# A change to a kernel

A Trainium2 kernel in raw Bass for eight cores. Each change is traced through the code before it is run; then its result is given, and at the end why.

## The inputs

From the reference program:

~~~python
D_MODEL = 1024
BATCH = 4
SEQ = 4096
DEPTH = 1
HEAD_DIM = 64
HEADS_PER_GROUP = D_MODEL // 128
ATT_GROUPS = ((128, 1), (512, 4), (2048, 16))
N_ATT_GROUPS = len(ATT_GROUPS)
N_ATT_HEADS = N_ATT_GROUPS * HEADS_PER_GROUP
ATT_WIDTH = N_ATT_HEADS * HEAD_DIM
ATT_OUT_WIDTH = HEADS_PER_GROUP * HEAD_DIM
ROT_DIM = HEAD_DIM // 4
ROPE_THETA = 500000.0
Q_BLOCK = 128
POOL_WINDOWS = (2, 4, 8, 16)
POOL_GROUPS = len(POOL_WINDOWS)
POOL_GROUP_WIDTH = D_MODEL // 8
POOL_WIDTH = POOL_GROUPS * POOL_GROUP_WIDTH
IN_WIDTH = 3 * ATT_WIDTH + POOL_WIDTH + 2 * D_MODEL
D_FF = -(-8 * D_MODEL // (3 * 256)) * 256
NORM_EPS = 1e-6
kernel_name = "hybrid_dilated_attn_pool_gated_block"
def setup_inputs(seed: int = 0) -> dict:
    key = jax.random.key(seed)
    ks = jax.random.split(key, 16)
    f32 = jnp.float32
    def dense(k, shape, fan_in):
        return jax.random.normal(k, shape, f32) * (fan_in ** -0.5)
    def gain(k, shape):
        return jnp.ones(shape, f32) + 0.02 * jax.random.normal(k, shape, f32)
    return {
        "x": jax.random.normal(ks[0], (BATCH, SEQ, D_MODEL), f32),
        "norm_mix": gain(ks[1], (DEPTH, D_MODEL)),
        "w_in": dense(ks[2], (DEPTH, D_MODEL, IN_WIDTH), D_MODEL),
        "w_pool_group": dense(ks[3], (DEPTH, POOL_GROUPS, POOL_GROUP_WIDTH, POOL_GROUP_WIDTH), POOL_GROUP_WIDTH),
        "pool_scale": gain(ks[4], (DEPTH, POOL_WIDTH)),
        "w_att_branch": dense(ks[5], (DEPTH, ATT_OUT_WIDTH, D_MODEL), ATT_OUT_WIDTH),
        "w_pool_branch": dense(ks[6], (DEPTH, POOL_WIDTH, D_MODEL), POOL_WIDTH),
        "w_out": dense(ks[7], (DEPTH, D_MODEL, D_MODEL), D_MODEL),
        "norm_ffn": gain(ks[8], (DEPTH, D_MODEL)),
        "w_ffn_gate": dense(ks[9], (DEPTH, D_MODEL, D_FF), D_MODEL),
        "w_ffn_up": dense(ks[10], (DEPTH, D_MODEL, D_FF), D_MODEL),
        "w_ffn_down": dense(ks[11], (DEPTH, D_FF, D_MODEL), D_FF),
        "norm_final": gain(ks[12], (D_MODEL,)),
    }
~~~

## The kernel

This version passes the check below. Parts that the changes do not touch are left out, as marked.

~~~python
import numpy as np
import concourse.bass as bass
import concourse.mybir as mybir
from concourse.bass_utils import run_bass_kernel_spmd
from contextlib import ExitStack
F32 = mybir.dt.float32
BF16 = mybir.dt.bfloat16
ALU = mybir.AluOpType
AF = mybir.ActivationFunctionType
D = 1024
S = 4096
NT = 2048
DFF = 2816
NJ = 22
# ... lines 15 to 18 left out
UT_H, UT_O, ATT = 0, 8192, 16384
CST, MSK, ONE = 20480, 20608, 21120
A0 = 21248
QK_OFF = (A0, A0 + 3744, A0 + 7968)
V_OFF = (A0 + 2112, A0 + 6048, A0 + 11040)
ACC = A0 + 14112
WP = A0 + 18208
PT = A0 + 21280
RP, RPS, RT1, RT2 = A0 + 22816, A0 + 23584, A0 + 24352, A0 + 24736
# ... lines 28 to 34 stand in the diff
WO = (A0 + 3072, A0 + 24352, A0 + 28192, A0 + 28704, A0 + 29216, A0 + 30912, A0 + 31424, MSK)
ACTT, RS2 = 8192, 19456
FT, SQ2 = ACC, A0
WGU = (RING, A0 + 3744, A0 + 5792)
WD = (A0 + 7840, A0 + 28192)
SIL = A0 + 10656
OST = (A0 + 27168, A0 + 27680, A0 + 2048, A0 + 2560)
LQK = (4224, 4608, 6144)
TOFF = (0, 2112, 4416)
PIECES = ((1536, 512), (2048, 512), (2560, 512), (3072, 512), (3584, 512), (1024, 512), (512, 512), (0, 512))
class Tok:
    __slots__ = ("sem", "val")
    def __init__(self, sem, val):
        self.sem, self.val = sem, val
# ... lines 49 to 51 left out
class Prog:
    ENGS = ("pe", "act", "dve", "pool", "sp")
    CE = ("pe", "act", "dve", "pool")
    def __init__(self, nc, es):
        self.nc, self.es = nc, es
        self.ops = {e: [] for e in self.ENGS}
        self.esem = {e: es.enter_context(nc.semaphore("es_" + e)) for e in self.CE}
        self.ecnt = {e: 0 for e in self.CE}
# ... lines 60 to 62 left out
    def dsem(self):
        self.nsem += 1
        return DSem(self.es.enter_context(self.nc.semaphore(f"ds{self.nsem}")))
    def _waits(self, eng, after):
        waits = []
        for t in after:
# ... lines 69 to 74 left out
            waits.append((t.sem, t.val))
        return waits
    def op(self, eng, fn, after=()):
        waits = self._waits(eng, after)
        self.ecnt[eng] += 1
        self.ops[eng].append((waits, fn, (self.esem[eng], 1)))
        return Tok(self.esem[eng], self.ecnt[eng])
    def dma(self, q, out, in_, ds, after=()):
        waits = self._waits(q, after)
        ds.cnt += 16
        self.ops[q].append((waits, lambda e: e.dma_start(out=out, in_=in_), (ds.sem, 16)))
        t = Tok(ds.sem, ds.cnt)
        self.dma_out.append(t)
        return t
    def wait(self, eng, after):
        waits = self._waits(eng, after)
        if waits:
            self.ops[eng].append((waits, None, None))
    def barrier(self):
# ... lines 94 to 97 left out
        toks = [Tok(self.esem[e], self.ecnt[e]) for e in self.CE if self.ecnt[e] > 0] + list(best.values())
        self.dma_out = []
        for e in self.ENGS:
            self.wait(e, toks)
    def emit(self):
        with self.nc.Block() as block:
            for e, deco in (("pe", block.tensor), ("act", block.scalar), ("dve", block.vector),
                            ("pool", block.gpsimd), ("sp", block.sync)):
                ops = self.ops[e]
                def body(eng, ops=ops):
                    for waits, fn, inc in ops:
                        for s, v in waits:
                            eng.wait_ge(s, v)
                        if fn is not None:
                            ins = fn(eng)
                            if inc is not None:
                                ins.then_inc(inc[0], inc[1])
                deco(body)
# ... lines 116 to 132 left out
def build_program():
    nc = bass.Bass("TRN2", target_bir_lowering=False)
    dr = lambda n, s, k="ExternalInput": nc.dram_tensor(n, list(s), F32, kind=k).ap()
    T = dict(
        x=dr("x", [128, 8 * 4096]), w_in=dr("w_in", [128, 8 * 7168]), tab=dr("tab", [128, 7488]), cst=dr("cst", [128, 128]),
        msk=dr("msk", [128, 1024]), wpg=dr("wpg", [128, 512]), wab=dr("wab", [128, 4 * D]), wpb=dr("wpb", [128, 4 * D]),
        wout=dr("wout", [128, 8 * D]), wgu=dr("wgu", [128, 16 * DFF]), wd=dr("wd", [128, 8 * DFF]),
        oT=dr("oT", [D, NT], "ExternalOutput"),
        rin=nc.dram_tensor("rin", [2, 32 * 6144], BF16, kind="Internal").ap(),
        rout=nc.dram_tensor("rout", [2, 32 * 6144], BF16, kind="Internal").ap())
    with ExitStack() as es:
        P = Prog(nc, es)
# ... lines 145 to 147 left out
def _body(nc, es, P, T):
    x, w_in, tab, cst, msk, wpg, wab, wpb, wout, wgu, wd, oT, rin, rout = [
        T[k] for k in ("x", "w_in", "tab", "cst", "msk", "wpg", "wab", "wpb", "wout", "wgu", "wd", "oT", "rin", "rout")]
    nview = [0]
    def at(name, off, n, dt):
        return nc.alloc_sbuf_tensor_at(name, [128, n], dt, offset=BASE + 4 * off)[:, :]
    ps_s = es.enter_context(nc.psum_tensor("ps_s", [128, 1024], F32))
    ps_o = es.enter_context(nc.psum_tensor("ps_o", [128, 1024], F32))
    ps_p = es.enter_context(nc.psum_tensor("ps_p", [128, 2048], F32))
    PSB = [ps_s[:, 0:512], ps_s[:, 512:1024], ps_o[:, 0:512], ps_o[:, 512:1024]] + \
          [ps_p[:, 512 * i:512 * i + 512] for i in range(4)]
    def f32(name, off, n):
        nview[0] += 1
        return at(f"{name}{nview[0]}", off, n, F32)
    def bf(name, off, n):
        nview[0] += 1
        return at(f"{name}{nview[0]}", off, n, BF16)
    def mm(out, lhsT, rhs, start, stop, after=()):
        return P.op("pe", lambda e: e.matmul(out, lhsT=lhsT, rhs=rhs, start=start, stop=stop), after)
    def mmx(out, lhsT, rhs, start, stop, after=()):
        return P.op("pe", lambda e: e.matmul(out, lhsT=lhsT, rhs=rhs, start=start, stop=stop,
                                             skip_group_check=True), after)
    def act(out, in_, func, after=(), **kw):
        return P.op("act", lambda e: e.activation(out=out, in_=in_, func=func, **kw), after)
    def tt(out, in0, in1, op, after=()):
        return P.op("dve", lambda e: e.tensor_tensor(out=out, in0=in0, in1=in1, op=op), after)
    def stt(out, in0, scalar, in1, op0, op1, after=()):
        return P.op("dve", lambda e: e.scalar_tensor_tensor(out=out, in0=in0, scalar=scalar, in1=in1,
                                                            op0=op0, op1=op1), after)
# ... lines 177 to 179 left out
    cstv = at("cst_s", CST, 128, F32)
    mskv = at("msk_s", MSK, 1024, BF16)
    onev = at("one_s", ONE, 128, BF16)
    tabv = at("tab_s", TABO, 7488, BF16)
    wpv = [at(f"wp{i}", o, 3072, BF16).rearrange("p (c n) -> p c n", c=8) for i, o in enumerate((WP, WP + 1536, WP2))]
    t_cst = P.dma("sp", cstv, cst, P.dsem())
    t_one = P.op("dve", lambda e: e.memset(onev, 1.0))
    def tile_of(w, o, c, n):
        return w[:, o:o + c * n].rearrange("p (c n) -> p c n", c=c)
    d_wp = [P.dsem() for _ in range(3)]
    d_tab = [P.dsem() for _ in range(3)]
    t_wp = [P.dma("pool", wpv[u], tile_of(w_in, 3072 * u, 8, 384), d_wp[u]) for u in range(2)]
    t_msk = P.dma("pool", mskv, msk, P.dsem())
    def load_tab(g, after):
        c = slice(TOFF[g], TOFF[g] + LQK[g] // 2)
        return P.dma("pool", tabv[:, c], tab[:, c], d_tab[g], after=after)
    bank_free = [None] * 4
    nbank = [0]
    def take_bank():
        k = nbank[0] % 4
        nbank[0] += 1
        return k, PSB[4 + k]
# ... lines 202 to 212 stand in the diff
    def squares(i):
# ... lines 214 to 221 stand in the diff
        k, ps = take_bank()
        t = None
        for c in range(8):
            t = mm(ps[:, 0:n], onev, u_of(i)[:, c, :], c == 0, c == 7, after=[ts[c], t_one, bank_free[k]])
        r = rsv[i % 2][:, 0:n]
        t_ln = act(r, ps[:, 0:n], AF.Ln, after=[t, t_cst, t_u[i - 2] if i > 1 else None], scale=1.0 / D,
                   bias=cstv[:, 96:97])
        bank_free[k] = t_ln
        t = act(r, r, AF.Exp, after=[t_ln], scale=-0.5)
        for c in range(8):
            t_uc[i][c] = t_u[i] = stt(u_of(i)[:, c, :], piece[i][:, c, :], cstv[:, c:c + 1], r, ALU.mult, ALU.mult,
                                      after=[t])
    qk = [at(f"qk{g}", QK_OFF[g], LQK[g], BF16) for g in range(3)]
    vs = [at(f"v{g}", V_OFF[g], NBLK[g] * 192, BF16).rearrange("p (b k) -> p b k", k=192) for g in range(3)]
    acc = [at(f"acc{e}", ACC + 2048 * e, 2048, F32) for e in range(2)]
# ... lines 237 to 245 stand in the diff
        t_ones[g] = P.op("dve", lambda e: e.memset(vs[g][:, :, 64:128], 1.0), after)
    slot_free = [None] * 3
    t_v = [None] * 12
    t_rope = [None] * 12
    def qk_item(u, wcol, src, col, n, dst, d, i_src=None):
        def emit():
            k, ps = take_bank()
            t = None
            for c in range(8):
                t = mm(ps[:, 0:n], wpv[u % 3][:, c, wcol:wcol + 128], src[:, c, col:col + n], c == 0, c == 7,
                       after=[t_wp[u], bank_free[k], t_uc[i_src][c] if i_src is not None else None])
            bank_free[k] = act(dst, by_residue(ps[:, 0:n], d), AF.Copy, after=[t, slot_free[u % 3]])
        return emit
    def v_item(u, batch, i_src=None):
        g = u % 3
        d = GROUPS[g][1]
        def emit():
            k, ps = take_bank()
            t = None
            for i, (b, src, s0) in enumerate(batch):
                for c in range(8):
                    t = mm(ps[:, i * 128:(i + 1) * 128], src[:, c, s0:s0 + 127 * d + 1:d], wpv[u % 3][:, c, 256:384],
                           c == 0, c == 7, after=[t_wp[u], bank_free[k], t_uc[i_src][c] if i_src is not None else None])
            nb, b0 = len(batch), batch[0][0]
            by = batch[1][0] - b0 if nb > 1 else 1
            outv = vs[g][:, b0:b0 + by * (nb - 1) + 1:by, :].rearrange("p b (h k) -> p b h k", k=64)[:, :, 0:3:2, :]
            inv = ps[:, 0:nb * 128].rearrange("p (b h k) -> p b h k", b=nb, h=2)
            if u < 2:
                t_v[u] = bank_free[k] = P.op("dve", lambda e: e.tensor_copy(out=outv, in_=inv), [t, slot_free[g]])
            else:
                t_v[u] = bank_free[k] = act(outv, inv, AF.Copy, after=[t, slot_free[g]])
        return emit
    d_r = [P.dsem() for _ in range(4)]
    rope_free = [None]
    def rope_gather(u):
# ... lines 281 to 285 left out
        t_q = Tok(P.esem["act"], P.ecnt["act"])
        for e in range(2):
            t = P.dma("sp", rows[16 * e:16 * e + 16, :], qk[g][64 * e:64 * e + 16, :], d_r[0], after=[t_q])
        t2 = P.dma("sp", rp[:, 0:n // 4], fine, d_r[1], after=[t, rope_free[0]])
        for e in range(2):
            for h in range(2):
                o, i = 64 * e + 32 * h, 64 * e + 32 - 32 * h
                t2 = P.dma("sp", rps[o:o + 32, 0:n // 4], fine[i:i + 32, :], d_r[1])
        return t2
    def rope_turn(u, t_in):
# ... lines 296 to 317 stand in the diff
        rope_free[0] = ts
    def v_blocks(g):
        d = GROUPS[g][1]
        blocks = []
        for b in range(16):
            r, qb = divmod(b, 16 // d)
            blocks.append((b, uto, r + 128 * d * qb))
        for r in range(d):
            blocks.append((16 + r, uth, 2048 - 128 * d + r))
# ... lines 327 to 331 left out
    def halo_item(u, m=0, i_src=None):
        g = u % 3
        d = GROUPS[g][1]
        h = 128 * d
        if g == 2:
            return qk_item(u, 128, uth, 512 * m, 512, own_dst(qk[g][:, 4096:6144], d, m), d, i_src)
        return qk_item(u, 128, uth, 2048 - h, h, by_residue_dst(qk[g][:, 4096:4096 + h], d), d, i_src)
# ... lines 339 to 353 left out
    pend = []
# ... lines 355 to 384 left out
    def weighted(item):
        u, s, i, t_m = item
        g = u % 3
        sp = u // 3
        m = s // 2
        tl = None
        for q, (b, pb) in enumerate(step_blocks(g, s)):
            for e in range(2):
                c = 256 * (s % 2) + 128 * q
                o = ps_o[:, 512 * e + c:512 * e + c + 128]
                p0 = 512 * e + 256 * q
                mmx(o, vs[g][:, pb, 64 * e:64 * e + 128], pts[i][:, p0:p0 + 128], s % 2 == 0 and q == 0, False,
                    after=[t_m, t_v[u], t_ones[g], o_free[e]])
                tl = mmx(o, vs[g][:, b, 64 * e:64 * e + 128], pts[i][:, p0 + 128:p0 + 256], False,
                         s % 2 == 1 and q == 1)
        pt_free[i] = tl
        if s == 7:
            slot_free[g] = tl
        if s % 2 == 0:
            return
        for e in range(2):
            po = ps_o[:, 512 * e:512 * e + 512]
            av = chunk_view(acc[e], g, m)
            if g == 0:
                acc_t[e] = o_free[e] = act(av, po, AF.Copy, after=[tl, att_done[m]])
            else:
                acc_t[e] = o_free[e] = tt(av, chunk_cont(po, g), av, ALU.add, after=[tl, acc_t[e]])
        if u % 3 == 2 and m == 3:
            for c in range(4):
                norm_q.append((sp, c))
    def finish(sp, c):
        j = c % 2
        nt = ntm[j]
        cols = slice(512 * c, 512 * c + 512)
        den = [acc[0][64:128, cols], acc[1][0:64, cols]]
        t = None
        for e in range(2):
            t = act(nt[64 * e:64 * e + 64, :], den[e], AF.Ln, after=[acc_t[0], acc_t[1], nt_free[j]])
        t = act(nt, nt, AF.Exp, after=[t], scale=-1.0)
        for e in range(2):
            pr = slice(64 * e, 64 * e + 64)
            att_done[c] = tt(att[pr, sp, cols], acc[e][pr, cols], nt[pr, :], ALU.mult, after=[t])
        nt_free[j] = att_done[c]
# ... lines 428 to 452 stand in the diff
            do_step()
        while pend and pend[0][0] <= u:
            weighted(pend.pop(0))
    def load_wp(u, after=None):
        t_wp.append(P.dma("pool", wpv[u % 3], tile_of(w_in, 3072 * u, 8, 384), d_wp[u % 3],
                          after=[Tok(P.esem["pe"], P.ecnt["pe"]), t_rope[u - 2], t_rope[u - 1]] if after is None else after))
    zw = [at(f"zw{gz}", WP + 512 * gz, 1024, BF16).rearrange("p (c n) -> p c n", c=8) for gz in range(4)]
    wpgv = at("wpgs", WP + 2048, 512, BF16)
    ones_of(0)
    ones_of(1)
    t_ld = [load_piece(i) for i in range(3)]
    b0, b1, b2 = v_blocks(0), v_blocks(1), v_blocks(2)
    sq = [squares(0)]
# ... lines 466 to 476 stand in the diff
        if k == 1:
# ... lines 478 to 484 stand in the diff
        m = i - 1
        todo = [own_item(0, 0, m, i), own_item(0, 1, m, i), own_item(1, 0, m, i), own_item(1, 1, m, i),
                v_item(0, b0[4 * m:4 * m + 4], i), v_item(1, b1[m:16:4], i)]
        for k, item in enumerate(todo):
            run(item, {1: 0, 3: 1}.get(k) if i == 4 else None)
            behind(k, i)
    slot_free[2] = t_u[5]
    ones_of(2, [t_u[5]])
    load_wp(3)
# ... lines 494 to 496 left out
    for k, item in enumerate(far):
# ... lines 498 to 503 left out
    for u in range(3, 12):
        retire(u - 3)
        items, nqk = unit_items(u)
        for k, item in enumerate(items):
            run(item, u if k == nqk - 1 else None)
        if u + 3 < 12:
            load_wp(u + 3)
        if u == 9:
            t_pe = Tok(P.esem["pe"], P.ecnt["pe"])
            t_zw = [P.dma("pool", zw[gz], tile_of(w_in, 36864 + 1024 * gz, 8, 128), P.dsem(), after=[t_pe])
                    for gz in range(3)]
        if u == 10:
            t_pe = Tok(P.esem["pe"], P.ecnt["pe"])
            t_zw.append(P.dma("pool", zw[3], tile_of(w_in, 36864 + 3072, 8, 128), P.dsem(), after=[t_pe]))
# ... lines 518 to 526 stand in the diff
    for gz in range(4):
        for c in range(8):
            t_halo = mm(psh[:, 16 * gz:16 * gz + 16], zw[gz][:, c, :], uth[:, c, 2032:2048], c == 0, c == 7,
                        after=[t_zw[gz], bank_free[kh]])
    halo_tok = [act(zbuf[gz][0][:, 0:16], psh[:, 16 * gz:16 * gz + 16], AF.Copy, after=[t_halo]) for gz in range(4)]
# ... lines 532 to 543 stand in the diff
            z, zn = zbuf[gz][kb], zbuf[gz][1 - kb]
            k, psz = take_bank()
            t = None
            for c in range(8):
                t = mm(psz[:], zw[gz][:, c, :], uto[:, c, cols], c == 0, c == 7, after=[bank_free[k]])
# ... lines 549 to 572 stand in the diff
        k, psp = take_bank()
        pre_free[gz] = mm(psp[:], wpgv[:, gz * 128:(gz + 1) * 128], pre[gz], True, True,
                          after=[t_p, t_wpg, bank_free[k]])
        t_pl[0] = bank_free[k] = act(poolt[gz][:, cols], psp[:], AF.Copy, after=[pre_free[gz], t_it, slot_free[0]],
                                     scale=cstv[:, 24 + gz:25 + gz])
    merged = bf("merged_", MERGED, 8 * 2048).rearrange("p (c t) -> p c t", c=8)
    ring = []
    for i in range(2):
        o = RING + 1536 * i
        ring.append((bf("ga_", o, 1024).rearrange("p (c n) -> p c n", c=8),
                     bf("gp_", o + 512, 1024).rearrange("p (c n) -> p c n", c=8),
                     bf("ab_", o + 1024, 512).rearrange("p (c n) -> p c n", c=4),
                     bf("pb_", o + 1280, 512).rearrange("p (c n) -> p c n", c=4)))
    sig = [[f32("sig_", SIG + (2 * i + k) * 512, 512) for k in range(2)] for i in range(2)]
    m12 = [[f32("m12_", M12 + (2 * i + k) * 512, 512) for k in range(2)] for i in range(2)]
    d_rg = [P.dsem(), P.dsem()]
    t_ring = [None] * 8
    def load_ring(dc, after):
        i = dc % 2
        ga, gp, ab, pb = ring[i]
        P.dma("pool", ga, tile_of(w_in, 40960 + 2048 * dc, 8, 128), d_rg[i], after=after)
# ... lines 594 to 606 stand in the diff
            pool_mm()
    while pend:
        weighted(pend.pop(0))
        if b1_pend:
            pool_mm()
    while b1_pend:
        pool_mm()
    while norm_q:
        finish(*norm_q.pop(0))
    def all_toks():
        return [Tok(P.esem[e], P.ecnt[e]) for e in P.CE]
    t_b1 = all_toks()
    P.wait("sp", t_b1)
# ... lines 620 to 629 stand in the diff
    t_mg = {}
    iters = [(dc, tg) for dc in range(8) for tg in range(4)]
    def gates(it):
        dc, tg = iters[it]
        s = it % 2
        ga, gp = ring[dc % 2][0:2]
        cols = slice(tg * 512, tg * 512 + 512)
        bA, bP = PSB[4 * s], PSB[4 * s + 1]
# ... lines 638 to 644 left out
    def branches(it):
        dc, tg = iters[it]
        s = it % 2
        ab, pb = ring[dc % 2][2:4]
        cols = slice(tg * 512, tg * 512 + 512)
# ... lines 650 to 655 left out
        t_m1 = tt(m12[s][0], bYA[:], sig[s][0], ALU.mult, after=[tYA, pfree[s][0], mfree[s]])
        t_m2 = tt(m12[s][1], bYP[:], sig[s][1], ALU.mult, after=[tYP, pfree[s][1]])
        pfree[s][2], pfree[s][3] = t_m1, t_m2
        sgfree[s] = t_m2
        t_mg[tg] = mfree[s] = tt(merged[:, dc, cols], m12[s][0], m12[s][1], ALU.add, after=[t_m1, t_m2])
    gates(0)
    for it in range(32):
        if it + 1 < 32:
            gates(it + 1)
# ... lines 665 to 670 stand in the diff
    ftv = bf("ftv_", FT, 8 * 1024).rearrange("p (c t) -> p c t", c=8)
    wguv = [bf("wguv_", o, 4096).rearrange("p (c n) -> p c n", c=8) for o in WGU]
    wdv = [bf("wdv_", o, 5632).rearrange("p (j n) -> p j n", j=NJ) for o in WD]
    sq2 = bf("sq2_", SQ2, 4096).rearrange("p (c t) -> p c t", c=8)
    sil = [f32("sil_", SIL + i * 512, 512) for i in range(2)]
    ost = [f32("ost_", o, 512) for o in OST]
    d_g = [P.dsem() for _ in range(3)]
    d_d = [P.dsem() for _ in range(2)]
    d_out = [P.dsem() for _ in range(4)]
    gfree = [[t_b2pe], [], []]
    dfree = [[], []]
    ostfree = [None] * 4
    out_toks = []
    C = dict(gi=0, di=0, oi=0, ofree2=[None] * 4)
    def norm_a(src_fn, after):
        return [act(sq2[:, c, :], src_fn(c), AF.Square, after=after) for c in range(8)]
    def norm_b(ts, psb, rsv, free=None):
        t = None
        for c in range(8):
            t = mm(psb[:], onev, sq2[:, c, :], c == 0, c == 7, after=[ts[c], t_one, free])
        t_ln = act(rsv, psb[:], AF.Ln, after=[t, t_cst], scale=1.0 / D, bias=cstv[:, 96:97])
        t_ex = act(rsv, rsv, AF.Exp, after=[t_ln], scale=-0.5)
        return t, t_ln, t_ex
    def make_c1(pp, first_after, ft_after):
        st = {}
        def src(tl_):
            tg = 2 * pp + tl_
            return lambda c: ht[c][:, tg * 512:tg * 512 + 512]
        def fin(tl_, t_ex):
            tg = 2 * pp + tl_
            for c in range(8):
                st["t_ft"] = stt(ftv[:, c, tl_ * 512:tl_ * 512 + 512], ht[c][:, tg * 512:tg * 512 + 512],
                                 cstv[:, 8 + c:9 + c], rs2[tl_], ALU.mult, ALU.mult, after=[t_ex] + list(ft_after))
        def s0():
            st["ts"] = norm_a(src(0), first_after() if callable(first_after) else first_after)
        def s1():
            t_mm, t_ln, t_ex = norm_b(st["ts"], PSB[0], rs2[0], C.get("free01"))
            fin(0, t_ex)
            st["ts"] = norm_a(src(1), [t_mm, Tok(P.esem["dve"], P.ecnt["dve"])])
        def s2():
# ... lines 711 to 744 stand in the diff
        for jb in range(11):
            if pp == 0 and jb == 0 and C.get("alt") is not None:
                wblk, t_w, i = C["alt"][0], C["alt"][1], None
            else:
                i = C["gi"] % 3
                C["gi"] += 1
                wblk = wguv[i]
                t_w = P.dma("pool", wblk, tile_of(wgu, 4096 * jb, 8, 512), d_g[i], after=gfree[i])
            for jj in range(2):
                j = 2 * jb + jj
                for tl_ in range(2):
                    lc = slice(tl_ * 512, tl_ * 512 + 512)
# ... lines 757 to 760 left out
                    for c in range(8):
                        tG = mm(bG[:], wblk[:, c, jj * 256:jj * 256 + 128], ftv[:, c, lc], c == 0, c == 7,
                                after=[t_w, t_ft, gufree[s][0]])
                    for c in range(8):
                        tU_ = mm(bU[:], wblk[:, c, jj * 256 + 128:jj * 256 + 256], ftv[:, c, lc], c == 0, c == 7,
                                 after=[gufree[s][1]])
                    t_s = act(sil[s], bG[:], AF.Silu, after=[tG, silfree[s]])
                    gufree[s][0] = t_s
# ... lines 769 to 787 stand in the diff
            C["di"] += 1
            t_w = P.dma("pool", wdv[i], tile_of(wd, 5632 * db, NJ, 256), d_d[i], after=dfree[i])
            for dd in range(2):
                dc = 2 * db + dd
                for tl_ in range(2):
                    tg = 2 * pp + tl_
                    cols = slice(tg * 512, tg * 512 + 512)
                    lc = slice(tl_ * 512, tl_ * 512 + 512)
                    b = it % 4
                    it += 1
                    t = None
                    for j in range(NJ):
# ... lines 800 to 817 stand in the diff
    steps, st0 = make_c1(0, all_toks, [])
    bfree = pfree[0][2:4] + pfree[1]
    it = 0
    for tg in range(4):
        cols = slice(tg * 512, tg * 512 + 512)
        for dc in range(8):
            b = it % 6
            it += 1
            t = None
            for c in range(8):
                t = mm(PSB[2 + b][:], wo[dc][:, c, :], merged[:, c, cols], c == 0, c == 7, after=[t_wo[dc], bfree[b], t_mg[tg]])
            bfree[b] = tt(ht[dc][:, cols], PSB[2 + b][:], ht[dc][:, cols], ALU.add, after=[t, t_h])
        if tg < 3:
# ... lines 831 to 862 stand in the diff
            best[id(t_.sem)] = t_
    P.wait("sp", list(best.values()))
_NC_CACHE = {}
def _host_consts(hf):
    f32 = np.float32
    inv_freq = 500000.0 ** (-(np.arange(0, 16, 2, dtype=np.float64)) / 16.0)
    pos = np.concatenate([np.arange(2048) + (hf - 1) * 2048, np.arange(2048) + hf * 2048]).astype(np.float64)
    ang = pos[None, :] * inv_freq[:, None]
    cs, sn = np.cos(ang).astype(f32), np.sin(ang).astype(f32)
    tab = np.zeros((128, 7488), f32)
    for g, (_, d) in enumerate(GROUPS):
# ... lines 874 to 876 left out
        cols = np.concatenate([own, own, halo])
        n = len(cols) // 4
        for p in range(128):
            row, quarter = (p // 4) % 16, p % 4
            at = cols[quarter * n:quarter * n + n]
# ... lines 882 to 889 left out
def make_in_maps(x, norm_mix, w_in, w_pool_group, pool_scale, w_att_branch, w_pool_branch,
# ... lines 891 to 894 left out
    cols = []
    for sp in range(4):
# ... lines 897 to 910 left out
    wd = tiled(np.asarray(w_ffn_down, f32)[0], np.arange(D), 256)
# ... lines 912 to 914 left out
    wout = tiled(np.asarray(w_out, f32)[0], np.arange(D), 128)
# ... lines 916 to 931 left out
        for gz in range(4):
# ... lines 933 to 952 left out
~~~

## The check

Each version is built for the chip and then run in the instruction-level simulator with its race detector on. The run must end, and the outputs must be finite and agree with the reference within bounds. A version can fail by a data race, a semaphore race, a deadlock, NaN or inf, wrong values, a read of memory that it has not written, or a refusal by the build. The simulator fills memory that was never written with NaN and refuses most reads of bytes that still belong to an earlier tile.

## Change 1, to the kernel above

~~~diff
--- before.py
+++ after.py
@@ -28,7 +28,6 @@
 TABO = A0 + 25120
 NTMP = A0 + 28864
 WP2 = A0 + 29888
-RTD = A0 + 31424
 POOLT = (A0, A0 + 1024, A0 + 2048, WP2)
 MERGED, HT4, HT5 = A0 + 3744, A0 + 11936, A0 + 18208
 SIG, M12, RING = ACC, ACC + 2048, TABO
@@ -202,11 +201,16 @@
     xbuf = [at("xs0", ATT, 4096, F32), at("xs1", ACC, 4096, F32), at("xs2", QK_OFF[2], 4096, F32)]
     rsv = [at(f"rs{j}", NTMP + 512 * j, 512, F32) for j in range(2)]
     d_x = [P.dsem() for _ in PIECES]
+    d_xh = [[P.dsem(), P.dsem()] for _ in range(2)]
     t_u = [None] * len(PIECES)
     t_uc = [[None] * 8 for _ in PIECES]
     piece = [xbuf[i % 3].rearrange("p (c t) -> p c t", c=8) for i in range(8)]
     def load_piece(i):
-        return P.dma("sp" if i < 5 else "pool", piece[i], tile_of(x, 4096 * i, 8, 512), d_x[i], after=[t_u[i - 3]] if i > 2 else [])
+        after = [t_u[i - 3]] if i > 2 else [t_wp[1]] if i else []
+        if i > 1:
+            return [P.dma("sp" if i < 5 else "pool", piece[i], tile_of(x, 4096 * i, 8, 512), d_x[i], after=after)] * 2
+        return [P.dma("sp", piece[i][:, 4 * h:4 * h + 4, :], tile_of(x, 4096 * i + 2048 * h, 4, 512), d_xh[i][h],
+                      after=after) for h in range(2)]
     def u_of(i):
         t0, n = PIECES[i]
         return uth[:, :, t0:t0 + n] if t0 < 2048 else uto[:, :, t0 - 2048:t0 - 2048 + n]
@@ -214,8 +218,8 @@
         ts = []
         for c in range(8):
             o, p = u_of(i)[:, c, :], piece[i][:, c, :]
-            ts.append(tt(o, p, p, ALU.mult, after=[t_ld[i]]) if i == 0 and c % 2 else
-                      act(o, p, AF.Square, after=[t_ld[i]]))
+            ts.append(tt(o, p, p, ALU.mult, after=[t_ld[i][c // 4]]) if i == 0 and c % 2 else
+                      act(o, p, AF.Square, after=[t_ld[i][c // 4]]))
         return ts
     def normalize(i, ts):
         n = PIECES[i][1]
@@ -237,9 +241,6 @@
     pts = [at(f"pt{i}", PT + 512 * i, 1024, BF16) for i in range(3)]
     rp, rps = at("rp", RP, 1536, BF16), at("rps", RPS, 1536, BF16)
     rt1, rt2 = at("rt1", RT1, 384, F32), at("rt2", RT2, 384, F32)
-    rtd = {0: (at("rtd0", RTD, 264, F32), at("rtd1", RTD + 264, 264, F32)),
-           11: (at("rtd2", TABO, 384, F32), at("rtd3", TABO + 384, 384, F32))}
-    rtd_free = [[]]
     ntm = [at(f"ntm{i}", NTMP + 512 * i, 512, F32) for i in range(2)]
     t_ones = [None] * 3
     def ones_of(g, after=()):
@@ -296,22 +297,18 @@
         g = u % 3
         n = LQK[g]
         h = n // 16
-        both = u in (0, 11)
-        t = dict(pool=None, dve=None)
+        t = None
+        def op(out, in0, in1, f, after):
+            return P.op("pool", lambda e: e.tensor_tensor(out=out, in0=in0, in1=in1, op=f), after)
         for j in range(4):
-            en = "dve" if both and j > 1 else "pool"
-            a, b = (rt1, rt2) if en == "pool" else rtd[u]
-            def op(out, in0, in1, f, after):
-                return P.op(en, lambda e: e.tensor_tensor(out=out, in0=in0, in1=in1, op=f), after)
             c = slice(j * h, j * h + h)
             tc = tabv[:, TOFF[g] + j * h:TOFF[g] + j * h + h]
             tsn = tabv[:, TOFF[g] + n // 4 + j * h:TOFF[g] + n // 4 + j * h + h]
-            t1 = op(a[:, 0:h], rp[:, c], tc, ALU.mult, [t_in, t_tab[g], t[en]] + rtd_free[0])
-            t2 = op(b[:, 0:h], rps[:, c], tsn, ALU.mult, [t[en]])
-            t[en] = op(rp[:, c], a[:, 0:h], b[:, 0:h], ALU.add, [t1, t2])
-        rtd_free[0] = [t["pool"]] if u == 10 else []
+            t1 = op(rt1[:, 0:h], rp[:, c], tc, ALU.mult, [t_in, t_tab[g], t])
+            t2 = op(rt2[:, 0:h], rps[:, c], tsn, ALU.mult, [t])
+            t = op(rp[:, c], rt1[:, 0:h], rt2[:, 0:h], ALU.add, [t1, t2])
         s = rout[u % 2, 0:32 * n]
-        ts = P.dma("pool", s.rearrange("(p x) -> p x", x=n // 4), rp[:, 0:n // 4], d_r[2], after=[t["pool"], t["dve"]])
+        ts = P.dma("pool", s.rearrange("(p x) -> p x", x=n // 4), rp[:, 0:n // 4], d_r[2], after=[t])
         rows = s.rearrange("(q x) -> q x", x=n)
         for e in range(2):
             t_rope[u] = P.dma("pool", qk[g][64 * e:64 * e + 16, :], rows[16 * e:16 * e + 16, :], d_r[3], after=[ts])
@@ -428,25 +425,24 @@
     steps = [(u, s) for u in range(12) for s in range(8)]
     ready = [None] * 12
     n_item = [0]
-    credit = [0.0]
-    RATE = [0.66]
+    since, need, spread = [0], [1], [1]
     LAG = 15
     def do_step():
+        if len(pend) > 1:
+            weighted(pend.pop(0))
         u, s = steps.pop(0)
         scores(u, s)
-        if len(pend) > 2:
-            weighted(pend.pop(0))
         if norm_q:
             finish(*norm_q.pop(0))
+        since[0], need[0] = 0, 1 + s % 2 * spread[0]
     def run(item, u_done=None):
         item()
         n_item[0] += 1
         if u_done is not None:
             rope_turn(u_done, rope_gather(u_done))
             ready[u_done] = n_item[0] + LAG
-        credit[0] = min(credit[0] + RATE[0], 1.5)
-        if credit[0] >= 1.0 and steps and ready[steps[0][0]] is not None and ready[steps[0][0]] <= n_item[0]:
-            credit[0] -= 1.0
+        since[0] += 1
+        if since[0] >= need[0] and steps and ready[steps[0][0]] is not None and ready[steps[0][0]] <= n_item[0]:
             do_step()
     def retire(u):
         while steps and steps[0][0] <= u:
@@ -466,11 +462,11 @@
     normalize(0, sq[0])
     t_ld.append(load_piece(3))
     sq.append(squares(1))
-    for item in (halo_item(1, 0, 0), halo_item(0, 0, 0), v_item(1, b1[16:20], 0), v_item(0, b0[16:17], 0)):
+    for item in (halo_item(0, 0, 0), v_item(0, b0[16:17], 0), halo_item(1, 0, 0), v_item(1, b1[16:20], 0)):
         run(item)
     normalize(1, sq[1])
     t_ld.append(load_piece(4))
-    load_wp(2, [t_ld[3]])
+    load_wp(2, [t_ld[3][1]])
     t_tab = []
     sq.append(squares(2))
     def behind(k, i):
@@ -478,7 +474,7 @@
             normalize(i + 1, sq[i + 1])
             if i + 4 < 8:
                 t_ld.append(load_piece(i + 4))
-                t_tab.append(load_tab(i - 1, [t_ld[i + 3]]))
+                t_tab.append(load_tab(i - 1, [t_ld[i + 3][1]]))
         if k == 3 and i + 2 < 8:
             sq.append(squares(i + 2))
     for i in range(1, 5):
@@ -518,9 +514,10 @@
             t_wpg = P.dma("pool", wpgv, wpg, P.dsem())
     zbuf = [[f32("zbuf_", (2 * i + k) * 528, 528) for k in range(2)] for i in range(4)]
     tab2 = {"dve": [f32("ta_", 4224 + 528 * i, 528) for i in range(2)],
-            "pool": [f32("tp_", 5280 + 528 * i, 528) for i in range(2)]}
-    t16 = f32("t16_", 6336, 16)
-    pre = [bf("pre_", 6352 + i * 256, 512) for i in range(4)]
+            "pool2": [f32("tp_", 5280 + 528 * i, 528) for i in range(2)],
+            "pool3": [f32("tp_", 6336 + 528 * i, 528) for i in range(2)]}
+    t16 = f32("t16_", 7392, 16)
+    pre = [bf("pre_", 7408 + i * 256, 512) if i < 3 else bf("pre_", WP2 + 1024, 512) for i in range(4)]
     poolt = [bf("poolt_", POOLT[gz], 2048) for gz in range(4)]
     t_it = Tok(P.esem["pe"], P.ecnt["pe"])
     kh, psh = take_bank()
@@ -532,12 +529,26 @@
     bank_free[kh] = halo_tok[3]
     pre_free = [None] * 4
     zb_free = [[None, None] for _ in range(4)]
-    tab_last = dict(dve=None, pool=None)
+    tab_last = dict(dve=None, pool2=None, pool3=None)
     b1_pend = []
     t_pl = [None]
+    late = []
+    def subtract(gz, kb, cur, z, t_c, en, cols, tg):
+        while any(b[0] == gz for b in b1_pend):
+            pool_mm()
+        t_p = stt(pre[gz], cur[:, 16:528], 1.0 / 2 ** (gz + 1), z[:, 16:528], ALU.mult, ALU.subtract,
+                  after=[t_c, pre_free[gz]])
+        if tg == 0:
+            t_f = tt(t16, cur[:, 16:32], cstv[:, 28 + gz * 16:28 + gz * 16 + 16], ALU.mult, after=[t_p])
+            t_p = tt(pre[gz][:, 0:16], t16, z[:, 16:32], ALU.subtract, after=[t_f])
+        zb_free[gz][kb] = t_p
+        tab_last[en] = t_p
+        b1_pend.append((gz, cols, t_p))
     def z_item(tg, gz):
         def emit():
-            if len(b1_pend) > 3:
+            while late and late[0][0] <= 4 * tg + gz:
+                subtract(*late.pop(0)[1])
+            if len(b1_pend) > 1:
                 pool_mm()
             cols = slice(tg * 512, tg * 512 + 512)
             kb = tg % 2
@@ -549,24 +560,22 @@
             t_z = act(z[:, 16:528], psz[:], AF.Copy, after=[t, zb_free[gz][kb]])
             bank_free[k] = t_z
             t_hn = act(zn[:, 0:16], z[:, 512:528], AF.Copy, after=[t_z, zb_free[gz][1 - kb]])
-            en = "pool" if gz > 1 else "dve"
+            en = f"pool{gz}" if gz > 1 else "dve"
             cur, lo, sh, t_c = z, 0, 1, t_z
             for lvl in range(gz + 1):
                 nxt, nlo = tab2[en][lvl % 2], lo + sh
                 o, a, b = nxt[:, nlo:528], cur[:, nlo:528], cur[:, nlo - sh:528 - sh]
-                t_c = P.op(en, lambda e, o=o, a=a, b=b: e.tensor_tensor(out=o, in0=a, in1=b, op=ALU.add),
+                t_c = P.op(en[0:4] if gz > 1 else en, lambda e, o=o, a=a, b=b: e.tensor_tensor(out=o, in0=a, in1=b, op=ALU.add),
                            [t_c, halo_tok[gz], tab_last[en]])
                 cur, lo = nxt, nlo
                 sh *= 2
-            t_p = stt(pre[gz], cur[:, 16:528], 1.0 / 2 ** (gz + 1), z[:, 16:528], ALU.mult, ALU.subtract,
-                      after=[t_c, pre_free[gz]])
-            if tg == 0:
-                t_f = tt(t16, cur[:, 16:32], cstv[:, 28 + gz * 16:28 + gz * 16 + 16], ALU.mult, after=[t_p])
-                t_p = tt(pre[gz][:, 0:16], t16, z[:, 16:32], ALU.subtract, after=[t_f])
-            zb_free[gz][kb] = t_p
-            tab_last[en] = t_p
+            tab_last[en] = t_c
             halo_tok[gz] = t_hn
-            b1_pend.append((gz, cols, t_p))
+            last = [gz, kb, cur, z, t_c, en, cols, tg]
+            if gz < 2:
+                subtract(*last)
+            else:
+                late.append((4 * tg + (4 if gz == 2 else 6), last))
         return emit
     def pool_mm():
         gz, cols, t_p = b1_pend.pop(0)
@@ -594,13 +603,15 @@
         P.dma("pool", gp, tile_of(w_in, 40960 + 2048 * dc + 1024, 8, 128), d_rg[i])
         P.dma("pool", ab, tile_of(wab, 512 * dc, 4, 128), d_rg[i])
         t_ring[dc] = P.dma("pool", pb, tile_of(wpb, 512 * dc, 4, 128), d_rg[i])
-    t_rp = [Tok(P.esem["pool"], P.ecnt["pool"]), t_rope[11], Tok(P.esem["dve"], P.ecnt["dve"])]
+    t_rp = [Tok(P.esem["pool"], P.ecnt["pool"]), t_rope[11]]
     load_ring(0, t_rp)
     load_ring(1, t_rp)
-    RATE[0] = 0.95
+    spread[0] = 0
     for tg in range(4):
         for gz in range(4):
             run(z_item(tg, gz))
+    while late:
+        subtract(*late.pop(0)[1])
     while steps:
         do_step()
         if b1_pend:
@@ -620,10 +631,7 @@
     ht = [f32("ht_", (UT_H + c * 2048) if c < 4 else HT4 if c == 4 else HT5 + 2048 * (c - 5), 2048) for c in range(8)]
     d_h = P.dsem()
     x_own = x[:, 4096:20480].rearrange("p (m c t) -> p m c t", m=4, c=8)
-    t_h = [P.dma("sp", ht[c].rearrange("p (m t) -> p m t", m=4), x_own[:, :, c, :], d_h) for c in range(8)][7]
     wo = [bf("wo_", WO[i], 1024).rearrange("p (c n) -> p c n", c=8) for i in range(8)]
-    P.wait("pool", t_b1)
-    t_wo = [P.dma("pool", wo[dc], tile_of(wout, 1024 * dc, 8, 128), P.dsem()) for dc in range(8)]
     sgfree = [None, None]
     mfree = [None, None]
     pfree = [[s_free[0], s_free[0], o_free[0], o_free[1]], list(bank_free)]
@@ -665,6 +673,12 @@
         branches(it)
         if it % 4 == 3 and it // 4 + 2 < 8:
             load_ring(it // 4 + 2, [Tok(P.esem["pe"], P.ecnt["pe"])])
+        if it == 7:
+            t_h = [P.dma("sp", ht[c].rearrange("p (m t) -> p m t", m=4), x_own[:, :, c, :], d_h, after=[t_ring[3]])
+                   for c in range(8)][7]
+        if it == 15:
+            P.wait("pool", t_b1)
+            t_wo = [P.dma("pool", wo[dc], tile_of(wout, 1024 * dc, 8, 128), P.dsem()) for dc in range(8)]
     t_b2pe = Tok(P.esem["pe"], P.ecnt["pe"])
     actt = bf("actt_", ACTT, NJ * 1024).rearrange("p (j t) -> p j t", j=NJ)
     rs2 = [f32("rs2_", RS2, 512), f32("rs2_", RS2 + 512, 512)]
@@ -711,34 +725,47 @@
             t_mm, t_ln, t_ex = norm_b(st["ts"], PSB[1], rs2[1], C.get("free01"))
             fin(1, t_ex)
         return [s0, s1, s2], st
-    def make_c4(pp):
-        st = {}
-        def src(tl_):
-            tg = 2 * pp + tl_
-            return lambda c: ht[c][:, tg * 512:tg * 512 + 512]
-        def fin(tl_, t_ex):
-            tg = 2 * pp + tl_
-            cols = slice(tg * 512, tg * 512 + 512)
-            for c in range(8):
-                k = C["oi"] % 4
-                C["oi"] += 1
-                t_o = stt(ost[k], ht[c][:, cols], cstv[:, 16 + c:17 + c], rs2[tl_], ALU.mult, ALU.mult,
-                          after=[t_ex, ostfree[k]])
-                ostfree[k] = P.dma("sp", oT[c * 128:(c + 1) * 128, cols], ost[k], d_out[k], after=[t_o])
-                out_toks.append(ostfree[k])
-        def s0():
-            st["ts"] = norm_a(src(0), all_toks())
-        def s1():
-            t_mm, t_ln, t_ex = norm_b(st["ts"], PSB[4], rs2[0])
-            C["ofree2"][0] = t_ln
-            fin(0, t_ex)
-            st["ts"] = norm_a(src(1), [t_mm])
-        def s2():
-            t_mm, t_ln, t_ex = norm_b(st["ts"], PSB[5], rs2[1])
-            C["ofree2"][1] = t_ln
-            fin(1, t_ex)
-        return [s0, s1, s2]
-    def c2(pp, t_ft, hooks):
+    def final_parts():
+        st = dict(first=None, mm=None, sq=[])
+        def ht_of(tg, c):
+            return ht[c][:, tg * 512:tg * 512 + 512]
+        def squares2(tg, c):
+            def emit():
+                if st["first"] is None:
+                    st["first"] = all_toks()
+                for k in (c, c + 1):
+                    st["sq"].append(act(sq2[:, k, :], ht_of(tg, k), AF.Square, after=st["first"] + [st["mm"]]))
+            return emit
+        def sums(tg):
+            def emit():
+                for c in range(8):
+                    t = mm(PSB[4 + tg], onev, sq2[:, c, :], c == 0, c == 7, after=[st["sq"][8 * tg + c], t_one])
+                st["mm"] = t
+            return emit
+        def roots():
+            for tg in range(2):
+                t = act(rs2[tg], PSB[4 + tg], AF.Ln, after=[st["mm"], t_cst], scale=1.0 / D, bias=cstv[:, 96:97])
+                C["ofree2"][tg] = t
+                st["r"] = act(rs2[tg], rs2[tg], AF.Exp, after=[t], scale=-0.5)
+        def scale2(tg, c):
+            def emit():
+                for k in (c, c + 1):
+                    i = C["oi"] % 4
+                    C["oi"] += 1
+                    t = stt(ost[i], ht_of(tg, k), cstv[:, 16 + k:17 + k], rs2[tg], ALU.mult, ALU.mult,
+                            after=[st["r"], ostfree[i]])
+                    ostfree[i] = P.dma("sp", oT[k * 128:(k + 1) * 128, tg * 512:tg * 512 + 512], ost[i], d_out[i],
+                                       after=[t])
+                    out_toks.append(ostfree[i])
+            return emit
+        parts = []
+        for tg in range(2):
+            parts += [squares2(tg, c) for c in range(0, 8, 2)] + [sums(tg)]
+        parts += [roots]
+        for tg in range(2):
+            parts += [scale2(tg, c) for c in range(0, 8, 2)]
+        return parts
+    def c2(pp, t_ft, parts):
         gufree = [[None, None], [None, None]]
         silfree = [None, None]
         it = 0
@@ -769,19 +796,12 @@
                     t_a = tt(actt[:, j, lc], bU[:], sil[s], ALU.mult, after=[tU_, t_s])
                     gufree[s][1] = t_a
                     silfree[s] = t_a
+                    if parts:
+                        parts.pop(0)()
             if i is not None:
                 gfree[i] = [Tok(P.esem["pe"], P.ecnt["pe"])]
-            if jb in hooks:
-                hooks[jb]()
-    def c3(pp, hooks, stats=None):
+    def c3(pp, hooks):
         t_act = Tok(P.esem["dve"], P.ecnt["dve"])
-        spend = []
-        sq_free = [None] * 8
-        def stat_mm():
-            t_sq, k, tl_s, dc_s = spend.pop(0)
-            sq_free[k] = mm(PSB[tl_s][:], onev, sq2[:, k, :], dc_s == 0, dc_s == 7,
-                            after=[t_sq, t_one] + list(stats.get("pre", [])))
-            stats["last"][tl_s] = sq_free[k]
         it = 0
         for db in range(4):
             i = C["di"] % 2
@@ -800,18 +820,62 @@
                         t = mm(PSB[4 + b][:], wdv[i][:, j, dd * 128:dd * 128 + 128], actt[:, j, lc], j == 0, j == NJ - 1,
                                after=[t_w, t_act, C["ofree2"][b]])
                     C["ofree2"][b] = tt(ht[dc][:, cols], PSB[4 + b][:], ht[dc][:, cols], ALU.add, after=[t])
-                    if stats is not None:
-                        k = stats["n"] % 8
-                        stats["n"] += 1
-                        t_sq = act(sq2[:, k, :], ht[dc][:, cols], AF.Square, after=[C["ofree2"][b], sq_free[k]])
-                        spend.append((t_sq, k, tl_, dc))
-                        if len(spend) > 2:
-                            stat_mm()
             dfree[i] = [Tok(P.esem["pe"], P.ecnt["pe"])]
             if db in hooks:
                 hooks[db]()
-        while spend:
-            stat_mm()
+    def c3_last():
+        t_act = Tok(P.esem["dve"], P.ecnt["dve"])
+        t_pe = Tok(P.esem["pe"], P.ecnt["pe"])
+        wds = [wdv[0], wdv[1]] + [bf("wdl_", o, 5632).rearrange("p (j n) -> p j n", j=NJ) for o in (WGU[1], FT)]
+        t_wd = [P.dma("pool", wds[db], tile_of(wd, 5632 * db, NJ, 256), P.dsem(), after=dfree[db] if db < 2 else [t_pe])
+                for db in range(4)]
+        t_tab2 = act(cstv[:, 97:98], cstv[:, 96:97], AF.Ln, after=[t_cst])
+        ostl = ost + [f32("ostl_", WGU[0] + 512 * i, 512) for i in range(4)] + sil
+        fin_q, fk, last_stat, st_free = [], [0], [None], [t_pe]
+        it = 0
+        ostf = [ostfree[k] for k in range(4)] + [None] * 6
+        od = d_out + [P.dsem() for _ in range(6)]
+        for pi, (t0, n) in enumerate(((1024, 512), (1536, 256), (1792, 256))):
+            lc = slice(t0 - 1024, t0 - 1024 + n)
+            cols = slice(t0, t0 + n)
+            kst = PSB[pi % 2][:, 0:n]
+            pend_sq = []
+            t_st = None
+            def stat():
+                k, t_sq = pend_sq.pop(0)
+                return mm(kst, onev, sq2[:, k, 0:n], k == 0, k == 7, after=[t_sq, t_one, st_free[0]])
+            for dc in range(8):
+                b = it % 4
+                it += 1
+                w = wds[dc // 2]
+                t = None
+                for j in range(NJ):
+                    t = mm(PSB[4 + b][:, 0:n], w[:, j, dc % 2 * 128:dc % 2 * 128 + 128], actt[:, j, lc], j == 0, j == NJ - 1,
+                           after=[t_wd[dc // 2], t_act, C["ofree2"][b]])
+                C["ofree2"][b] = tt(ht[dc][:, cols], PSB[4 + b][:, 0:n], ht[dc][:, cols], ALU.add, after=[t])
+                pend_sq.append((dc, act(sq2[:, dc, 0:n], ht[dc][:, cols], AF.Square,
+                                        after=[C["ofree2"][b], t_tab2, last_stat[0]])))
+                if len(pend_sq) > 2:
+                    t_st = stat()
+                if fin_q:
+                    fin_q.pop(0)()
+            while pend_sq:
+                t_st = stat()
+            last_stat[0] = t_st
+            r = rs2[pi % 2][:, 0:n]
+            t_ln = act(r, kst, AF.Ln, after=[t_st], scale=1.0 / D, bias=cstv[:, 96:97])
+            t_ex = act(r, r, AF.Exp, after=[t_ln], scale=-0.5)
+            for dc in range(8):
+                def fin(dc=dc, r=r, cols=cols, n=n, t_ex=t_ex):
+                    k = fk[0] % 10
+                    fk[0] += 1
+                    t_o = stt(ostl[k][:, 0:n], ht[dc][:, cols], cstv[:, 16 + dc:17 + dc], r, ALU.mult, ALU.mult,
+                              after=[t_ex, ostf[k]])
+                    ostf[k] = P.dma("sp", oT[dc * 128:(dc + 1) * 128, cols], ostl[k][:, 0:n], od[k], after=[t_o])
+                    out_toks.append(ostf[k])
+                fin_q.append(fin)
+        while fin_q:
+            fin_q.pop(0)()
     wgu_alt = bf("wgu_alt_", ACTT + 18 * 512, 4096).rearrange("p (c n) -> p c n", c=8)
     C["alt"] = (wgu_alt, P.dma("pool", wgu_alt, tile_of(wgu, 0, 8, 512), P.dsem(), after=[t_b2pe]))
     C["free01"] = pfree[0][1]
@@ -831,32 +895,14 @@
             steps[tg]()
     t_b3pe = Tok(P.esem["pe"], P.ecnt["pe"])
     gfree[1] = gfree[2] = [t_b3pe]
-    c2(0, Tok(P.esem["dve"], P.ecnt["dve"]), {})
+    c2(0, Tok(P.esem["dve"], P.ecnt["dve"]), [])
     t_c2pe = Tok(P.esem["pe"], P.ecnt["pe"])
     steps1, st1 = make_c1(1, all_toks(), [t_c2pe])
     steps1[0]()
     c3(0, {0: steps1[1], 1: steps1[2]})
-    steps4 = make_c4(0)
-    steps4[0]()
-    c2(1, st1["t_ft"], {0: steps4[1], 1: steps4[2]})
-    t_pre = all_toks()
-    fstats = dict(n=0, last=[None, None], pre=t_pre)
-    P.wait("act", t_pre)
-    c3(1, {}, stats=fstats)
-    for tl_ in range(2):
-        tg = 2 + tl_
-        cols = slice(tg * 512, tg * 512 + 512)
-        t_ln = act(rs2[tl_], PSB[tl_][:], AF.Ln, after=[fstats["last"][tl_], t_cst], scale=1.0 / D, bias=cstv[:, 96:97])
-        t_ex = act(rs2[tl_], rs2[tl_], AF.Exp, after=[t_ln], scale=-0.5)
-        for c in range(8):
-            k16 = tl_ * 8 + c
-            if k16 < 4:
-                slot, dsem_, pre_ = ost[k16], d_out[k16], [ostfree[k16]]
-            else:
-                slot, dsem_, pre_ = f32("ost_", WGU[(k16 - 4) // 4] + (k16 % 4) * 512, 512), d_out[k16 % 4], []
-            t_o = stt(slot, ht[c][:, cols], cstv[:, 16 + c:17 + c], rs2[tl_], ALU.mult, ALU.mult,
-                      after=[t_ex] + pre_)
-            out_toks.append(P.dma("sp", oT[c * 128:(c + 1) * 128, cols], slot, dsem_, after=[t_o]))
+    parts = final_parts()
+    c2(1, st1["t_ft"], parts)
+    c3_last()
     best = {}
     for t_ in out_toks:
         if id(t_.sem) not in best or best[id(t_.sem)].val < t_.val:
~~~

### Trace

1. Hunks in order.
- `RTD` goes, and with it the `rtd` views and the DVE half of `rope_turn`.
- Pieces 0 and 1 of x load as two halves on the new `d_xh`; `t_ld[i]` becomes a pair.
- `do_step` calls `weighted` before `scores`; `credit`/`RATE` become `since`/`need`/`spread`.
- The first four items are reordered.
- The window sums get three table pairs, moved `t16` and `pre`, and `subtract` is deferred through `late`.
- `t_rp` loses its DVE token.
- The `ht` loads move to it 7 and the `wo` loads to it 15.
- `make_c4` becomes `final_parts`, run inside `c2(1)`.
- `c3_last` replaces `c3(1)` and the tail, with new SBUF views and ten semaphores.

2. Split load. Half h takes `x` at 4096i + 2048h, 4x512 elements, into `piece[i][:, 4h:4h+4, :]`. Chunk c waits `t_ld[i][c // 4]`, so c=3 takes half 0 and c=4 half 1. For i>1 the pair holds one token twice. `t_wp[1]` exists before piece 1 uses it. `normalize` reads the piece only after Exp, which follows all eight squares through the sum matmuls. Printed uses of `t_ld` all index the pair; any use in lines 494 to 503 is unseen.

3. Rope. Every op is now on pool: t1 waits `t`, t2 waits `t`, and the add waits [t1, t2], so no GpSimd read relies on program order alone. The Trainium skill's "GPSIMD Engine Reference" says consecutive Pool instructions are not a barrier between cores. Across units, `t_in` follows the gather, whose first `rp` write waits `rope_free` = ts, which waited the last add. `rt1` and `rt2` are covered. No DVE op reads `tabv` any more, so `t_rp` with the pool count and `t_rope[11]` covers the ring's overwrite of TABO.

4. Step order. Could `weighted` overwrite `acc` before `finish` is issued? Step N: weighted(2,7) fills `norm_q`, then finish c=0. N+1: weighted(3,0), finish 1. N+2: weighted(3,1) writes chunk 0 after `att_done[0]`, which is fresh. N+4 writes chunk 1, also fresh. `pts` has three slots and at most two entries are pending after a step, so `pt_free` of the slot reused has been issued.

5. Rate. After even s, need is 1, after odd s 2: two steps per three items, as 0.66 gave. The first steps fall on items r, r+1, r+3, r+4; the credit rule gives the same, with weighted(0,1) at the fourth. First use of `acc` after the x pieces is therefore not earlier.

6. `pool_mm` now fires at len > 1, so at item 2 instead of item 4. It writes `poolt` over unit 9's `qk` and `v`, guarded by `slot_free[0]` as held then. Has weighted(9,7) been issued? `retire(8)` runs at the start of u=11. Unit 11 has 12 qk and 8 v items by its shapes, and 12 steps run in it: (9,4) to (10,7). weighted(9,7) goes at step (10,1), before any z item. The guard is current.

7. Bytes of the window buffers, in words: zbuf 0..4224, ta ..5280, tp ..6336, second tp ..7392, t16 ..7408, three `pre` to 8176, below uto at 8192. `pre[3]` takes WP2+1024..WP2+1280; `poolt[3]` ends at WP2+1024. Is wp slot 2 still read by unit 11? `pre[3]` is written after t_c, after t_z, after a PE matmul issued later than unit 11's; matmuls complete in order. `wo[5]` lies on it but loads after `P.wait("pool", t_b1)`.

8. `late` by hand. n=2 (gz 2) is queued for 4, n=3 (gz 3) for 6. n=4 subtracts gz 2 of tg 0; n=6 subtracts gz 3, then runs gz 2 of tg 1; n=7 runs gz 3 of tg 1. Middle: n=10 subtracts gz 3 of tg 1 before n=11. Last: targets 16 and 18 drain after the loop. In every case `zb_free` and `tab_last` are reset before the next item of that gz, so z, zn and the tables are not rewritten under a pending read. `subtract` first empties `b1_pend` of its gz, so `pre_free` is current. `en[0:4]` yields "pool"; the argument list matches. `t16` is rewritten after the new stt's own DVE count, which includes the earlier read.

9. Moved loads. SP still waits `t_b1` before the `ht` DMAs. `t_ring[3]` is set by `load_ring` at it 7, just above. `gates` reads uto from 8192 up, while `ht` 0 to 3 end at 8192, and `ht` 4 to 7 miss MERGED (A0+3744..11936). `wo[1]` ends at A0+24864 and `wo[2]` starts at A0+28192, where the ring ends. `load_ring(2)` before the pool wait is guarded by its PE token. `t_h` and `t_wo` are bound before the out projection.

10. `final_parts`: 19 parts against 44 slots in `c2(1)`, so all run. tg 1 squares wait `st["mm"]` of tg 0 for `sq2`. Banks 4 and 5: sums wait squares that waited `all_toks()`, so the `c3(0)` adds are done. Lines 757 to 760, which choose bG and bU, are left out; the removed hooks also put norm sums in banks 4 and 5 inside `c2(1)`, between blocks. Ln sets `ofree2[tg]`, which the next matmul into that bank waits on. `st["r"]` is the second Exp and covers the first in ACT order.

11. `c3_last` memory. `wdl_` at A0+3744..6560 lies on WGU[1] and WGU[2], below WD[0] at 7840; at FT it is 14112..16928, clear of `ht`. Both wait `t_pe`, after every PE read of those weights and `ftv`. `ostl` adds A0+25120..27168 and `sil`; their writers wait t_ex, after c2. `cstv` column 97 has no printed reader, and tables end at column 92.

12. `c3_last` order. `st_free` stays `t_pe`: is bank 0 rewritten at pi=2 while pi=0's Ln reads it? The first stat matmul waits a Square on ACT issued after that Ln; ScalarE is strict FIFO and the token counts completions. Does Ln into `rs2[0]` at pi=2 overtake pi=0's `fin`? All eight are popped during pi=1, and t_st depends on later DVE adds. `sq2` reuse waits `last_stat`. Stats use banks 0 and 1, sums 4 to 7, so no open group is cleared. Output slots wait `ostf[k]` modulo 10, each with its own semaphore. Columns 1024+512+256+256 reach 2048; `actt` uses t0-1024.

13. Deadlock: each wait names a token already issued in program order, so no cycle can form. Semaphores number roughly 65 of the 256 on the core, of which some are reserved.

14. Weighing: no fault was found. The riskiest access is the deferred `subtract` reading `zbuf` and the tables, closed by `while late and late[0][0] <= 4 * tg + gz`; next is bank 0 at pi=2, closed by the Square token. The remaining risk lies in left-out lines. The forecast is a pass.

Verdict before the run: it passes the check (chance of passing: 88 in 100).

### Result

The version passed the check. It also gave the right result on a Trainium2 chip.

## Why change 1 passed

A near version failed with a data race:

~~~text
RaceCondition: Single-core race (core 0)
WRITE(pre_19_98) without proper synchronization with prior op READ(pre_19_98) which is PE instruction #4942, but this WRITE is only synchronized with PE instructions through #4924.
Prior Instruction I-5607 :  PE Matmult out=[dt.float32@ps_p_set+1024:[[2048, 128], [1, 512]]] in=[dt.bfloat16@pre_19_98_set:[[512, 128], [1, 512]], dt.bfloat16@wpgs_79_set+384:[[512, 128], [1, 128]]] start_tensor_calc=True stop_tensor_calc=True tile_size=(128, 128) tile_position=(0, 0)  update:S[es_pe]++1
[cut]
~~~

From that version to this one:

~~~diff
--- before.py
+++ after.py
@@ -535,4 +535,6 @@
     late = []
     def subtract(gz, kb, cur, z, t_c, en, cols, tg):
+        while any(b[0] == gz for b in b1_pend):
+            pool_mm()
         t_p = stt(pre[gz], cur[:, 16:528], 1.0 / 2 ** (gz + 1), z[:, 16:528], ALU.mult, ALU.subtract,
                   after=[t_c, pre_free[gz]])
@@ -547,5 +549,5 @@
             while late and late[0][0] <= 4 * tg + gz:
                 subtract(*late.pop(0)[1])
-            if len(b1_pend) > 2:
+            if len(b1_pend) > 1:
                 pool_mm()
             cols = slice(tg * 512, tg * 512 + 512)
~~~

The easiest break is the reuse of `pre[3]` in the final drain. Against the matmul that reads `pre[gz]`, `subtract` orders its write only by `pre_free[gz]` (`t_c` covers PE only through the z matmuls of its item), and that token changes only when `pool_mm` issues the matmul reading `pre[gz]`.

With `len(b1_pend) > 2`, the queue after the last `z_item` holds gz 1 and gz 3 (tg 2). In the drain gz 2 joins, then gz 3 of tg 3 is subtracted with the tg 2 matmul still unissued. Its `pre_free[3]` names the tg 1 matmul. The message names a WRITE of `pre_19_98` against a PE read with `wpgs_79_set+384`, which is gz 3; with the queue run by hand, this last pair is the only one in which the earlier matmul is still unissued.

`len(b1_pend) > 1` alone leaves gz 3 then gz 2 queued at that point, so it does not suffice. `while any(b[0] == gz for b in b1_pend): pool_mm()` issues the tg 2 matmul first, and the stt then waits on it. The threshold by itself was not run. The deciding rule comes from the code: a token orders only an operation already issued when it is captured. In the kernel before the change each `subtract` ran inside its own item, and more than four entries never stood queued, so the same gz had always been popped.

The trace in hindsight. The forecast was right. Step 8 decided it: "`subtract` first empties `b1_pend` of its gz, so `pre_free` is current". It did not show that the loop is needed once, at the last gz 3 subtract of the drain, and step 14 names the zbuf and table reads as riskiest rather than the `pre[3]` rewrite. Recounted, the 19 parts against 44 slots, the word sums to 8176, the two steps per three items and the late targets 16 and 18 all hold. Steps 2, 5, 6 and 10 lean on left-out lines. The pass settles those doubts for the simulator, and the chip run gave the right result. The semaphore total of step 13 is an estimate.

To carry over. When a consumer and the reuse of its buffer are both deferred through queues, run the queues by hand through the final drain, and check that the consumer has been issued before the rewrite captures its free token.
